# A change to a kernel

A Trainium2 kernel in raw Bass for eight cores. Each change is traced through the code before it is run; then its result is given, and at the end why.

## The inputs

From the reference program:

~~~python
D_MODEL = 1024
BATCH = 8
SEQ = 2048
DEPTH = 2
CHUNK = 64
PLE_DIM = 256
EPS = 1e-6
HG_HEADS = 4
HG_DK = 128
HG_DV = 128
HG_WIDTH = HG_HEADS * HG_DK
CONV_WIDTH = 512
CONV_K = 31
D_FF = 2816
FFN_CONV_K = 3
COL_Q = HG_WIDTH
COL_F = HG_WIDTH
COL_I = HG_HEADS * HG_DV
COL_OG = HG_HEADS * HG_DV
COL_GLU = 2 * CONV_WIDTH
COL_GATE = 2 * D_MODEL
SPLITS = tuple(int(v) for v in np.cumsum([COL_Q, COL_F, COL_I, COL_OG, COL_GLU, D_MODEL]))
IN_COLS = COL_Q + COL_F + COL_I + COL_OG + COL_GLU + COL_GATE
kernel_name = "hybrid_hgrn2_conformer_convffn_ple"
def setup_inputs(seed: int = 0) -> dict:
    key = jax.random.key(seed)
    ks = iter(jax.random.split(key, 32))
    nrm = lambda shape, scale: jax.random.normal(next(ks), shape, jnp.float32) * scale
    gain = lambda shape: 1.0 + nrm(shape, 0.01)
    return {
        "x": nrm((BATCH, SEQ, D_MODEL), 1.0),
        "p": nrm((DEPTH, BATCH, SEQ, PLE_DIM), 1.0),
        "g_mix": gain((DEPTH, D_MODEL)),
        "w_in": nrm((DEPTH, D_MODEL, IN_COLS), D_MODEL ** -0.5),
        "hg_lb_logits": nrm((DEPTH, HG_WIDTH), 0.5),
        "hg_norm_g": gain((DEPTH, HG_DV)),
        "w_br_a": nrm((DEPTH, HG_HEADS * HG_DV, D_MODEL), (HG_HEADS * HG_DV) ** -0.5),
        "b_glu": nrm((DEPTH, COL_GLU), 0.01),
        "conv_w": nrm((DEPTH, CONV_K, CONV_WIDTH), CONV_K ** -0.5),
        "conv_b": nrm((DEPTH, CONV_WIDTH), 0.01),
        "ln_g": gain((DEPTH, CONV_WIDTH)),
        "ln_b": nrm((DEPTH, CONV_WIDTH), 0.01),
        "w_br_b": nrm((DEPTH, CONV_WIDTH, D_MODEL), CONV_WIDTH ** -0.5),
        "w_out": nrm((DEPTH, D_MODEL, D_MODEL), D_MODEL ** -0.5),
        "g_ffn": gain((DEPTH, D_MODEL)),
        "w_up": nrm((DEPTH, D_MODEL, 2 * D_FF), D_MODEL ** -0.5),
        "ffn_conv_w": nrm((DEPTH, FFN_CONV_K, 2 * D_FF), FFN_CONV_K ** -0.5),
        "ffn_conv_b": nrm((DEPTH, 2 * D_FF), 0.01),
        "w_down": nrm((DEPTH, D_FF, D_MODEL), D_FF ** -0.5),
        "g_ple": gain((DEPTH, D_MODEL)),
        "w_ple_gate": nrm((DEPTH, D_MODEL, D_MODEL), D_MODEL ** -0.5),
        "w_ple_proj": nrm((DEPTH, PLE_DIM, D_MODEL), PLE_DIM ** -0.5),
        "g_final": gain((D_MODEL,)),
    }
~~~

## The kernel

This version passes the check below. Parts that the changes do not touch are left out, as marked.

~~~python
from contextlib import ExitStack
import numpy as np
import concourse.bass as bass
import concourse.mybir as mybir
from concourse.bass_utils import run_bass_kernel_spmd
F32 = mybir.dt.float32
BF16 = mybir.dt.bfloat16
AF = mybir.ActivationFunctionType
ALU = mybir.AluOpType
D = 1024
SEQ = 2048
T = 1024
NHALF = 2
DEPTH = 2
EPS = 1e-6
DFF = 2816
PH = 4
NG = 16
NLAG = 9
TAU = T // PH
HALO = NLAG - 1
NCOL = 280
C_GMIX, C_GFFN, C_GPLE, C_GFIN, C_HGN, C_BGLU, C_CB, C_LNG, C_LNB, C_FW, C_FB, C_LG0, C_LG1 = (
    0, 8, 16, 24, 32, 33, 41, 57, 73, 89, 221, 265, 269)
NCONST = 128 + 128 + 512 + 32 + 128
ARENA = 77824
NSLOT = 5
class Tl:
    __slots__ = ("ap", "w", "r", "dsem", "dcnt", "name", "dead")
    def __init__(self, ap, name=""):
        self.ap = ap
        self.w = None
        self.r = {}
        self.dsem = None
        self.dcnt = 0
        self.name = name
        self.dead = False
class Bank:
    __slots__ = ("ap", "parts")
    def __init__(self, ap, parts):
        self.ap = ap
        self.parts = parts
def _flat(ts):
    for t in ts:
        if isinstance(t, Bank):
            for p_ in t.parts:
                yield p_
        else:
            yield t
class Prog:
    ENG = ("pe", "act", "dve", "pool", "sp")
    def __init__(self, nc, es):
        self.nc = nc
        self.es = es
        self.q = {e: [] for e in self.ENG}
        self.cnt = {e: 0 for e in self.ENG}
        self.sem = {e: es.enter_context(nc.semaphore("s_" + e)) for e in self.ENG}
        self.seen = {e: {} for e in self.ENG}
        self.nsem = 0
    def new_sem(self):
        self.nsem += 1
        return self.es.enter_context(self.nc.semaphore("d%d" % self.nsem))
    def _wait(self, eng, deps):
        for k, v in deps.items():
            if self.seen[eng].get(k, 0) >= v:
                continue
            self.seen[eng][k] = v
            sem = self.sem[k] if isinstance(k, str) else k
            self.q[eng].append(lambda e, sem=sem, v=v: e.wait_ge(sem, v))
    def _deps(self, eng, reads, writes):
        deps = {}
        def add(k, v):
            if v > deps.get(k, 0):
                deps[k] = v
# ... lines 75 to 86 left out
        return deps
    def op(self, eng, fn, reads=(), writes=(), inc=True):
        self._wait(eng, self._deps(eng, reads, writes))
        if inc:
            self.cnt[eng] += 1
            c = self.cnt[eng]
            sem = self.sem[eng]
            self.q[eng].append(lambda e, fn=fn, sem=sem: fn(e).then_inc(sem, 1))
        else:
            c = self.cnt[eng] + 1
# ... lines 97 to 100 left out
        for t in _flat(writes):
            t.w = (eng, c)
            t.r = {}
    def dma(self, eng, fn, out_t=None, in_t=None, sem_t=None):
        reads = [in_t] if in_t is not None else []
        writes = [out_t] if out_t is not None else []
        self._wait(eng, self._deps(eng, reads, writes))
        st = out_t if out_t is not None else sem_t
        if st.dsem is None:
            st.dsem = self.new_sem()
        st.dcnt += 16
        sem, v = st.dsem, st.dcnt
        self.q[eng].append(lambda e, fn=fn, sem=sem: fn(e).then_inc(sem, 16))
        if out_t is not None:
            out_t.w = (sem, v)
            out_t.r = {}
        if in_t is not None:
            in_t.r[sem] = v
    def dmas(self, fns, out_t, ins=()):
        for eng in sorted({e for e, _ in fns}):
# ... lines 121 to 124 left out
        for eng, fn in fns:
            out_t.dcnt += 16
            self.q[eng].append(lambda e, fn=fn, sem=sem: fn(e).then_inc(sem, 16))
        out_t.w = (sem, out_t.dcnt)
        out_t.r = {}
# ... lines 130 to 134 left out
        def _(e):
            for f in q["pe"]:
                f(e)
        @block.scalar
        def _(e):
            for f in q["act"]:
                f(e)
        @block.vector
        def _(e):
            for f in q["dve"]:
                f(e)
        @block.gpsimd
        def _(e):
            for f in q["pool"]:
                f(e)
        @block.sync
        def _(e):
            for f in q["sp"]:
                f(e)
def build_nc(n_layers=DEPTH):
    nc = bass.Bass("TRN2", target_bir_lowering=False)
    dr = {}
    def din(name, shape):
        dr[name] = nc.dram_tensor(name, list(shape), F32, kind="ExternalInput").ap()
        return dr[name]
    xT = din("xT", [D, SEQ])
    pT = din("pT", [DEPTH, 256, SEQ])
    cvec_d = din("cvec", [DEPTH, 128, NCOL])
    const_d = din("consts", [128, NCONST])
    cwv_d = din("cwv", [DEPTH, 128, NG * NLAG * PH])
    w_in = din("w_in", [DEPTH, D, 5120])
    w_br_a = din("w_br_a", [DEPTH, 512, D])
    w_br_b = din("w_br_b", [DEPTH, 512, D])
    w_out = din("w_out", [DEPTH, D, D])
    w_up = din("w_up", [DEPTH, D, 2 * DFF])
    w_down = din("w_down", [DEPTH, DFF, D])
    w_pg = din("w_ple_gate", [DEPTH, D, D])
    w_pp = din("w_ple_proj", [DEPTH, 256, D])
    scr_u = [nc.dram_tensor("scr_u%d" % i, [128, T], BF16, kind="Internal").ap() for i in range(4)]
    scr_n = nc.dram_tensor("scr_n", [4, 128, T], BF16, kind="Internal").ap()
    outT = nc.dram_tensor("outT", [D, SEQ], F32, kind="ExternalOutput").ap()
    with ExitStack() as es:
        x_sb = es.enter_context(nc.sbuf_tensor("x_sb", [128, 8, SEQ], F32))
        h_sb = es.enter_context(nc.sbuf_tensor("h_sb", [128, 8, T], BF16))
        ws_sb = es.enter_context(nc.sbuf_tensor("ws_sb", [128, NSLOT, 4096], BF16))
        ar = es.enter_context(nc.sbuf_tensor("arena", [128, ARENA // 2], BF16))
        cv_sb = es.enter_context(nc.sbuf_tensor("cv_sb", [128, DEPTH, NCOL], F32))
        ident_sb = es.enter_context(nc.sbuf_tensor("ident", [128, 128], BF16))
        ones_sb = es.enter_context(nc.sbuf_tensor("ones", [128, 128], BF16))
        mask_sb = es.enter_context(nc.sbuf_tensor("mask", [128, 128], F32))
        smask_sb = es.enter_context(nc.sbuf_tensor("smask", [128, 512], F32))
        S32_sb = es.enter_context(nc.sbuf_tensor("S32", [128, 512], F32))
        uhalo_sb = es.enter_context(nc.sbuf_tensor("uhalo", [128, NG, HALO], BF16))
        cwv_sb = es.enter_context(nc.sbuf_tensor("cwv_sb", [128, DEPTH, NG, NLAG * PH], BF16))
        i32_sb = es.enter_context(nc.sbuf_tensor("i32", [128, 32], BF16))
        ones4_sb = es.enter_context(nc.sbuf_tensor("ones4", [128, 128], BF16))
        stash_sb = es.enter_context(nc.sbuf_tensor("stash", [128, 44, 2], BF16))
        lb_sb = es.enter_context(nc.sbuf_tensor("lb", [128, 4, 4], F32))
        lbc_sb = es.enter_context(nc.sbuf_tensor("lbc", [128, 2, 4], F32))
        hsm_sb = es.enter_context(nc.sbuf_tensor("hsm", [128, 3, 32], F32))
        lbs_sb = es.enter_context(nc.sbuf_tensor("lbs", [128, 2, 2, 4], F32))
        pss = [es.enter_context(nc.psum_tensor("ps%d" % i, [128, 1024], F32)) for i in range(4)]
        P = Prog(nc, es)
        block = es.enter_context(nc.Block())
        xt = [[[Tl(x_sb[:, kc, hf * T + t_ * 512:hf * T + (t_ + 1) * 512], "x%d_%d_%d" % (kc, hf, t_)) for t_ in range(2)]
               for hf in range(NHALF)] for kc in range(8)]
        xs = [[Bank(x_sb[:, kc, hf * T:(hf + 1) * T], xt[kc][hf]) for hf in range(NHALF)] for kc in range(8)]
        h = [[Tl(h_sb[:, kc, t_ * 512:(t_ + 1) * 512], "h%d_%d" % (kc, t_)) for t_ in range(2)] for kc in range(8)]
        slots = [Tl(ws_sb[:, i, :], "slot%d" % i) for i in range(NSLOT)]
        cv = [Tl(cv_sb[:, l, :], "cv%d" % l) for l in range(DEPTH)]
        ident = Tl(ident_sb[:], "ident")
        ones = Tl(ones_sb[:], "ones")
        mask = Tl(mask_sb[:], "mask")
        smask = Tl(smask_sb[:], "smask")
        S32 = Tl(S32_sb[:], "S32")
        uhalo = Tl(uhalo_sb[:], "uhalo")
        su_t = [Tl(scr_u[i], "scr_u%d" % i) for i in range(4)]
        sn_t = [Tl(scr_n[i], "scr_n%d" % i) for i in range(4)]
        cwv = [Tl(cwv_sb[:, l], "cwv%d" % l) for l in range(DEPTH)]
        i32 = Tl(i32_sb[:], "i32")
        ones4 = Tl(ones4_sb[:], "ones4")
        stash = Tl(stash_sb[:], "stash")
        lbt = Tl(lb_sb[:], "lb")
        lbc = Tl(lbc_sb[:], "lbc")
        elc = Tl(hsm_sb[:, 0, :], "elc")
        emc = Tl(hsm_sb[:, 1, :], "emc")
        mm_ = Tl(hsm_sb[:, 2, :], "m")
        lbs = Tl(lbs_sb[:], "lbs")
        bank_t = [Tl(pss[i // 2][:, (i % 2) * 512:(i % 2 + 1) * 512], "bank%d" % i) for i in range(8)]
        bank1 = [Bank(t.ap, (t,)) for t in bank_t]
        bank2 = [Bank(pss[k][:, :], (bank_t[2 * k], bank_t[2 * k + 1])) for k in range(4)]
        ring = {"one": list(range(8)), "two": [0, 1, 2, 3], "i1": 0, "i2": 0}
        def set_banks(one, two):
            ring["one"], ring["two"], ring["i1"], ring["i2"] = list(one), list(two), 0, 0
        def ps():
            t = bank1[ring["one"][ring["i1"] % len(ring["one"])]]
            ring["i1"] += 1
            return t
        def ps2():
            t = bank2[ring["two"][ring["i2"] % len(ring["two"])]]
            ring["i2"] += 1
            return t
        live = []
        def AR(off, nbytes, dtype=BF16, name=""):
            assert off % 4 == 0 and nbytes % 4 == 0 and off + nbytes <= ARENA, (name, off, nbytes)
            v = ar[:, off // 2:(off + nbytes) // 2]
            if dtype == F32:
                v = v.bitcast(F32)
            t = Tl(v, name)
            keep = []
            for (o, e_, old) in live:
                if o < off + nbytes and off < e_:
                    old.dead = True
                    for k, val in old.r.items():
                        if t.r.get(k, 0) < val:
                            t.r[k] = val
                    if old.w:
                        k, val = old.w
                        if t.r.get(k, 0) < val:
                            t.r[k] = val
                else:
                    keep.append((o, e_, old))
            live[:] = keep
            live.append((off, off + nbytes, t))
            return t
        def mm(out_t, out_ap, l_t, l_ap, r_t, r_ap, start, stop, inc):
            P.op("pe", lambda e: e.matmul(out_ap, l_ap, r_ap, start=start, stop=stop),
                 reads=[l_t, r_t], writes=[out_t], inc=inc)
        def act(out_t, out_ap, in_t, in_ap, func, bias=None, scale=None, rd=()):
            kw = {}
            if bias is not None:
                kw["bias"] = bias
            if scale is not None:
                kw["scale"] = scale
            P.op("act", lambda e: e.activation(out=out_ap, in_=in_ap, func=func, **kw),
                 reads=[in_t] + list(rd), writes=[out_t])
        def tt(out_t, out_ap, a_t, a_ap, b_t, b_ap, op, eng="dve"):
            P.op(eng, lambda e: e.tensor_tensor(out=out_ap, in0=a_ap, in1=b_ap, op=op),
                 reads=[a_t, b_t], writes=[out_t])
        def stt(out_t, out_ap, a_t, a_ap, scalar, b_t, b_ap, op0, op1, rd=()):
            P.op("dve", lambda e: e.scalar_tensor_tensor(out=out_ap, in0=a_ap, scalar=scalar, in1=b_ap, op0=op0, op1=op1),
                 reads=[a_t, b_t] + list(rd), writes=[out_t])
        def ts(out_t, out_ap, a_t, a_ap, s1, s2, op0, op1=None, rd=(), eng="dve"):
            if op1 is None:
                P.op(eng, lambda e: e.tensor_scalar(out=out_ap, in0=a_ap, scalar1=s1, scalar2=None, op0=op0),
                     reads=[a_t] + list(rd), writes=[out_t])
            else:
                P.op(eng, lambda e: e.tensor_scalar(out=out_ap, in0=a_ap, scalar1=s1, scalar2=s2, op0=op0, op1=op1),
                     reads=[a_t] + list(rd), writes=[out_t])
        def cp(out_t, out_ap, in_t, in_ap, eng="dve"):
            P.op(eng, lambda e: e.tensor_copy(out=out_ap, in_=in_ap), reads=[in_t], writes=[out_t])
        def mset(t, ap, val, eng="dve"):
            P.op(eng, lambda e: e.memset(ap, val), writes=[t])
        blocks = []
        wstate = {"emitted": 0, "released": -1}
        def wadd(fns):
            blocks.append(fns)
            return len(blocks) - 1
        def w_emit_upto(n):
            while wstate["emitted"] < min(n + 1, len(blocks)):
                i = wstate["emitted"]
                st = slots[i % NSLOT]
                P.dmas([("pool", lambda e, fn=fn, st=st: fn(e, st.ap)) for fn in blocks[i]], st)
                wstate["emitted"] += 1
        def wtile(i):
            assert i < wstate["emitted"], (i, wstate)
            assert i > wstate["released"]
            return slots[i % NSLOT]
        def wrel(i):
            assert i == wstate["released"] + 1, (i, wstate)
            wstate["released"] = i
            w_emit_upto(i + NSLOT)
        def blk_k(src, l, k, c0, ncol):
            def fn(e, sap):
                return e.dma_start(out=sap[:, 0:k * ncol].rearrange("p (k n) -> p k n", k=k),
                                   in_=src[l, :, c0:c0 + ncol].rearrange("(k p) n -> p k n", p=128))
            return fn
        def blk_br(l, c0):
            def fa(e, sap):
                return e.dma_start(out=sap[:, 0:2048].rearrange("p (k n) -> p k n", k=4),
                                   in_=w_br_a[l, :, c0:c0 + 512].rearrange("(k p) n -> p k n", p=128))
            def fb(e, sap):
                return e.dma_start(out=sap[:, 2048:4096].rearrange("p (k n) -> p k n", k=4),
                                   in_=w_br_b[l, :, c0:c0 + 512].rearrange("(k p) n -> p k n", p=128))
            return [fa, fb]
        def blk_wd(l, kh, c0):
            def fn(e, sap):
                return e.dma_start(out=sap[:, 0:2816].rearrange("p (k n) -> p k n", k=11),
                                   in_=w_down[l, kh * 1408:(kh + 1) * 1408, c0:c0 + 256].rearrange("(k p) n -> p k n", p=128))
            return fn
        def plan_pass(l, stages):
            W = {}
# ... lines 327 to 348 left out
        plans = {}
# ... lines 350 to 358 left out
        def load_x(hf, t_):
            c0 = hf * T + t_ * 512
            for kc in range(8):
                P.dma("sp", lambda e, kc=kc: e.dma_start(out=xt[kc][hf][t_].ap, in_=xT[kc * 128:(kc + 1) * 128, c0:c0 + 512]),
                      out_t=xt[kc][hf][t_])
# ... lines 364 to 379 left out
        def lb_ap(l, hd):
            return lbs.ap[:, l, 1, hd:hd + 1], lbs.ap[:, l, 0, hd:hd + 1], lbs
        NSCR = 65536
        def norm_steps(l, hf, gcol, dst, act_only):
            nsq = [AR(NSCR + i * 1024, 1024, BF16, "nsq%d" % i) for i in range(8)]
            nrs = [AR(NSCR + 8192 + i * 2048, 2048, F32, "nrs%d" % i) for i in range(2)]
            ss = [None, None]
            def squares(t_):
                for kc in range(8):
                    xk = xt[kc][hf][t_]
                    if act_only or kc % 2 == 0:
                        act(nsq[kc], nsq[kc].ap, xk, xk.ap, AF.Square)
                    else:
                        tt(nsq[kc], nsq[kc].ap, xk, xk.ap, xk, xk.ap, ALU.mult)
            def sums(t_):
                ss[t_] = ps()
                for kc in range(8):
                    mm(ss[t_], ss[t_].ap, ones, ones.ap, nsq[kc], nsq[kc].ap, kc == 0, kc == 7, True)
            def root(t_):
                act(nrs[t_], nrs[t_].ap, ss[t_], ss[t_].ap, AF.Ln, bias=EPS, scale=1.0 / D)
                act(nrs[t_], nrs[t_].ap, nrs[t_], nrs[t_].ap, AF.Exp, scale=-0.5)
            def scaled(t_, k0):
                for kc in range(k0, k0 + 4):
                    stt(dst[kc][t_], dst[kc][t_].ap, xt[kc][hf][t_], xt[kc][hf][t_].ap, cv[l].ap[:, gcol + kc:gcol + kc + 1],
                        nrs[t_], nrs[t_].ap, ALU.mult, ALU.mult, rd=[cv[l]])
            squares(0)
            yield
            sums(0)
            squares(1)
            yield
            sums(1)
            root(0)
            root(1)
            yield
            scaled(0, 0)
            yield
            scaled(0, 4)
            yield
            scaled(1, 0)
            yield
            scaled(1, 4)
            yield
        def weave(main, side):
            for _ in main:
                if side is not None:
                    next(side, None)
            if side is not None:
                for _ in side:
                    pass
        def kview(st, k, ncol):
            return st.ap[:, 0:k * ncol].rearrange("p (k n) -> p k n", k=k)
        def mixer(l, hf, W):
            cvl = cv[l]
            set_banks(range(8), range(4))
            sog = [AR(c * 1024, 1024, BF16, "sog%d" % c) for c in range(8)]
            sogv = ar[:, 0:4096].rearrange("p (c h t) -> p c h t", c=8, h=4)
            CB = 16384
            QT = [AR(CB + c * 3072, 1024, BF16, "QT%d" % c) for c in range(8)]
            KT = [AR(CB + c * 3072 + 1024, 1024, BF16, "KT%d" % c) for c in range(8)]
            Vtok = [AR(CB + c * 3072 + 2048, 1024, BF16, "V%d" % c) for c in range(8)]
            qkv = ar[:, CB // 2:CB // 2 + 12288].rearrange("p (c x h t) -> p c x h t", c=8, x=3, h=4)
            Ktok = [AR(40960 + i * 1024, 1024, BF16, "Ktok%d" % i) for i in range(2)]
            Sb2 = [AR(43008 + i * 1024, 1024, BF16, "Sb%d" % i) for i in range(2)]
            smT = [AR(45056 + i * 1024, 1024, BF16, "smT%d" % i) for i in range(2)]
            Sp = [S32, AR(47104, 2048, F32, "Sp1")]
            osq_ = [AR(49152 + i * 1024, 1024, BF16, "osq%d" % i) for i in range(2)]
            osd = AR(51200, 2048, F32, "osd")
            ot_ = [AR(53248 + i * 2048, 2048, F32, "ot%d" % i) for i in range(2)]
            for i in range(2):
                mset(smT[i], smT[i].ap.rearrange("p (h v) -> p h v", h=4)[64:128, :, 0:64], 0.0)
            tmp = [[AR(57344 + (s * 5 + i) * 2048, 2048, F32, "tmp%d_%d" % (s, i)) for i in range(5)] for s in range(2)]
            elc3 = elc.ap.rearrange("p (h c) -> p h c", h=4)
            emc3 = emc.ap.rearrange("p (h c) -> p h c", h=4)
            m3 = mm_.ap.rearrange("p (h c) -> p h c", h=4)
            if hf == 0:
                mset(S32, S32.ap, 0.0)
            wf, wq = wtile(W["f"]), wtile(W["q"])
            wfv, wqv = kview(wf, 8, 512), kview(wq, 8, 512)
            wv, wg = wtile(W["v"]), wtile(W["og"])
            wvv, wgv = kview(wv, 8, 512), kview(wg, 8, 512)
            def gate_mm(hd, t_, which):
                hs = slice(hd * 128, (hd + 1) * 128)
                p_ = ps()
                for kc in range(8):
                    x_ = h[kc][t_]
                    if which == "v":
                        mm(p_, p_.ap, x_, x_.ap[:, hs], wv, wvv[:, kc, :], kc == 0, kc == 7, kc == 7)
                    else:
                        w_, wv_ = {"f": (wf, wfv), "q": (wq, wqv), "og": (wg, wgv)}[which]
                        mm(p_, p_.ap, w_, wv_[:, kc, hs], x_, x_.ap, kc == 0, kc == 7, kc == 7)
                return p_
            def gate_ev(hd, t_, pf, pq, pv, pz):
                lb_a, oml_a, lb_t = lb_ap(l, hd)
                A, G, B, C, Fq = tmp[hd % 2]
                cs = slice(t_ * 4, (t_ + 1) * 4)
                j = t_ * 4 + hd
                act(A, A.ap, pf, pf.ap, AF.Tanh, scale=0.5)
                act(Fq, Fq.ap, pq, pq.ap, AF.Silu)
                act(Bank(None, sog[cs]), sogv[:, cs, hd, :], pz, pz.ap.rearrange("p (c t) -> p c t", c=4), AF.Silu)
                ts(A, A.ap, A, A.ap, oml_a, lb_a, ALU.mult, ALU.add, rd=[lb_t])
                cp(Vtok[j], Vtok[j].ap, pv, pv.ap)
                ts(G, G.ap, A, A.ap, -1.0, 1.0, ALU.mult, ALU.add)
            def gate_ph2(hd, t_):
                A, G, B, C, Fq = tmp[hd % 2]
                cs = slice(t_ * 4, (t_ + 1) * 4)
                four = lambda t: t.ap.rearrange("p (c t) -> p c t", c=4)
                act(B, B.ap, A, A.ap, AF.Ln)
                P.op("dve", lambda e, C=C, B=B: e.tensor_tensor_scan(out=C.ap, data0=smask.ap, data1=B.ap, initial=0.0,
                                                                     op0=ALU.mult, op1=ALU.add),
                     reads=[smask, B], writes=[C])
                cp(mm_, m3[:, hd, cs], C, C.ap[:, 63::128])
                act(emc, emc3[:, hd, cs], mm_, m3[:, hd, cs], AF.Exp)
                tt(C, four(C), C, four(C), mm_, m3[:, hd, cs].unsqueeze(2).to_broadcast([128, 4, 128]), ALU.subtract)
                act(B, B.ap, C, C.ap, AF.Exp)
                act(A, A.ap, C, C.ap, AF.Exp, scale=-1.0)
                cp(elc, elc3[:, hd, cs], B, B.ap[:, 127::128])
                tt(Bank(None, QT[cs]), qkv[:, cs, 0, hd, :], Fq, four(Fq), B, four(B), ALU.mult)
                tt(Bank(None, KT[cs]), qkv[:, cs, 1, hd, :], G, four(G), A, four(A), ALU.mult)
            for t_ in range(2):
                for hp_ in range(2):
                    hds = (2 * hp_, 2 * hp_ + 1)
                    last = t_ == 1 and hp_ == 1
                    if last:
                        pt = {}
                        for nm in ("f", "q", "v", "og"):
                            for hd in hds:
                                pt[hd, nm] = gate_mm(hd, t_, nm)
                            wrel(W[nm])
                        for hd in hds:
                            gate_ev(hd, t_, *[pt[hd, nm] for nm in ("f", "q", "v", "og")])
                    else:
                        for hd in hds:
                            gate_ev(hd, t_, *[gate_mm(hd, t_, nm) for nm in ("f", "q", "v", "og")])
                    for hd in hds:
                        gate_ph2(hd, t_)
            us = [AR(8192 + i * 2048, 2048, BF16, "us%d" % i) for i in range(2)]
            sgt = [AR(12288 + i * 2048, 2048, F32, "sgt%d" % i) for i in range(2)]
            UW = TAU + HALO
            uP = [AR(57344 + cc * 4 * UW * 2, 4 * UW * 2, BF16, "uP%d" % cc) for cc in range(4)]
            uPv = [t.ap.rearrange("p (q t) -> p q t", q=4) for t in uP]
            NDG = 4
            dgP = [AR(65792 + i * 2304, 2304, BF16, "dgP%d" % i) for i in range(NDG)]
            wa, wb = wtile(W["glua"]), wtile(W["glub"])
            wav, wbv = kview(wa, 8, 512), kview(wb, 8, 512)
            uc32 = [None] * 4
            lnst = {}
            def build_dg(g):
                d = dgP[g % NDG]
                tt(d, d.ap.rearrange("p (m c) -> p m c", c=32), i32, i32.ap.unsqueeze(1).to_broadcast([128, NLAG * PH, 32]),
                   cwv[l], cwv[l].ap[:, g, :].unsqueeze(2).to_broadcast([128, NLAG * PH, 32]), ALU.mult,
                   eng="pool" if g % 2 == 0 else "dve")
            def to_phases(cc):
                P.dma("sp", lambda e: e.dma_start(out=su_t[cc].ap, in_=us[cc % 2].ap), out_t=su_t[cc], in_t=us[cc % 2])
                src = su_t[cc].ap.rearrange("(q c) (f t) -> f c q t", q=4, f=PH)
                P.dmas([("sp", lambda e, f_=f_: e.dma_start(out=uPv[cc][32 * f_:32 * f_ + 32, :, HALO:UW], in_=src[f_]))
                        for f_ in range(PH)], uP[cc], [su_t[cc]])
            def fill_steps():
                set_banks((2, 3, 4, 5, 6, 7), ())
                for cc in range(4):
                    if hf == 0:
                        mset(uP[cc], uPv[cc][:, :, 0:HALO], 0.0)
                    else:
                        cp(uP[cc], uPv[cc][:, :, 0:HALO], uhalo, uhalo.ap[:, 4 * cc:4 * cc + 4, :])
                for cc in range(4):
                    usv = us[cc % 2].ap.rearrange("p (f t) -> p f t", f=PH)
                    for t_ in range(2):
                        if cc == 1 and t_ == 1:
                            set_banks((5, 6, 7), ())
                        pg = ps()
                        for kc in range(8):
                            mm(pg, pg.ap, wb, wbv[:, kc, cc * 128:(cc + 1) * 128], h[kc][t_], h[kc][t_].ap, kc == 0, kc == 7, kc == 7)
                        sg = sgt[t_]
                        act(sg, sg.ap, pg, pg.ap, AF.Sigmoid, bias=cvl.ap[:, C_BGLU + 4 + cc:C_BGLU + 5 + cc], rd=[cvl])
                        yield
                        pa = ps()
                        for kc in range(8):
                            mm(pa, pa.ap, wa, wav[:, kc, cc * 128:(cc + 1) * 128], h[kc][t_], h[kc][t_].ap, kc == 0, kc == 7, kc == 7)
                        stt(us[cc % 2], usv[:, :, t_ * 128:(t_ + 1) * 128],
                            pa, pa.ap.rearrange("p (t f) -> p f t", f=PH), cvl.ap[:, C_BGLU + cc:C_BGLU + cc + 1],
                            sg, sg.ap.rearrange("p (t f) -> p f t", f=PH), ALU.add, ALU.mult, rd=[cvl])
                        if cc >= 2:
                            build_dg((cc - 2) * 2 + t_)
                        yield
                    to_phases(cc)
                wrel(W["glub"])
                wrel(W["glua"])
                for g2 in range(NG // 2):
                    cc = g2 // 2
                    pc = ps()
                    if uc32[cc] is None:
                        uc32[cc] = AR(CB + cc * 4096, 4096, F32, "uc32_%d" % cc)
                    for j in range(2):
                        g = 2 * g2 + j
                        q_ = g % 4
                        d = dgP[g % NDG]
                        for m in range(NLAG):
                            mm(pc, pc.ap[:, j * TAU:(j + 1) * TAU], d, d.ap[:, m * 128:(m + 1) * 128],
                               uP[cc], uPv[cc][:, q_, HALO - m:HALO - m + TAU], m == 0, m == NLAG - 1, m == NLAG - 1)
                        act(uc32[cc], uc32[cc].ap[:, q_ * TAU:(q_ + 1) * TAU], pc, pc.ap[:, j * TAU:(j + 1) * TAU], AF.Identity,
                            bias=cvl.ap[:, C_CB + g:C_CB + g + 1], rd=[cvl])
                        if g + NDG < NG:
                            build_dg(g + NDG)
                    if hf == 0 and g2 % 2 == 1:
                        cp(uhalo, uhalo.ap[:, 4 * cc:4 * cc + 4, :], uP[cc], uPv[cc][:, :, TAU:UW])
                    yield
                ucb = [AR(8192 + i * 2048, 2048, BF16, "ucb%d" % i) for i in range(2)]
                sqb = [AR(12288 + i * 2048, 2048, BF16, "sqb%d" % i) for i in range(2)]
                p1, p2 = bank1[6], bank1[7]
                for cc in range(4):
                    cp(ucb[cc % 2], ucb[cc % 2].ap, uc32[cc], uc32[cc].ap)
                    act(sqb[cc % 2], sqb[cc % 2].ap, uc32[cc], uc32[cc].ap, AF.Square)
                    for src_, dst_ in ((ucb[cc % 2], p1), (sqb[cc % 2], p2)):
                        for q_ in range(4):
                            mm(dst_, dst_.ap[:, 0:TAU], ones4, ones4.ap, src_, src_.ap[:, q_ * TAU:(q_ + 1) * TAU],
                               cc == 0 and q_ == 0, cc == 3 and q_ == 3, q_ == 3)
                    yield
                mt, vt = AR(75008, 1024, F32, "mt"), AR(76032, 1024, F32, "vt")
                act(mt, mt.ap, p1, p1.ap[:, 0:TAU], AF.Identity, scale=1.0 / 512)
                tt(vt, vt.ap, mt, mt.ap, mt, mt.ap, ALU.mult)
                stt(vt, vt.ap, p2, p2.ap[:, 0:TAU], 1.0 / 512, vt, vt.ap, ALU.mult, ALU.subtract)
                act(vt, vt.ap, vt, vt.ap, AF.Ln, bias=EPS)
                act(vt, vt.ap, vt, vt.ap, AF.Exp, scale=-0.5)
                lnst["mt"], lnst["vt"] = mt, vt
            p_tr, p_sc, p_kv, p_o, p_ss = bank1[0:5]
            p_trb = p_tr.ap.bitcast(BF16)
            def rec_steps():
                h3 = lambda ap: ap.rearrange("p (h v) -> p h v", h=4)
                def keys(c):
                    kt = Ktok[c % 2]
                    for hd in range(4):
                        hs = slice(hd * 128, (hd + 1) * 128)
                        P.op("pe", lambda e, hs=hs: e.transpose(p_trb[:, hs], KT[c].ap[:, hs], ident.ap),
                             reads=[KT[c], ident], writes=[p_tr], inc=(hd == 3))
                    act(kt, kt.ap, p_tr, p_trb[:, 0:512], AF.Copy)
                    for hd in range(4):
                        b0 = hd * 128
                        mm(p_sc, p_sc.ap[:, b0 + 64:b0 + 128], KT[c], KT[c].ap[:, b0:b0 + 128], QT[c], QT[c].ap[:, b0 + 64:b0 + 128],
                           True, True, False)
                        mm(p_sc, p_sc.ap[0:64, b0:b0 + 64], KT[c], KT[c].ap[:, b0:b0 + 64], QT[c], QT[c].ap[:, b0:b0 + 64],
                           True, True, hd == 3)
                    sm, sm3, sc3 = smT[c % 2], h3(smT[c % 2].ap), h3(p_sc.ap)
                    tt(sm, sm3[:, :, 64:128], p_sc, sc3[:, :, 64:128],
                       mask, mask.ap[:, 64:128].unsqueeze(1).to_broadcast([128, 4, 64]), ALU.mult)
                    tt(sm, sm3[0:64, :, 0:64], p_sc, sc3[0:64, :, 0:64],
                       mask, mask.ap[0:64, 0:64].unsqueeze(1).to_broadcast([64, 4, 64]), ALU.mult)
                def outer(c):
                    kt = Ktok[c % 2]
                    for hd in range(4):
                        hs = slice(hd * 128, (hd + 1) * 128)
                        mm(p_kv, p_kv.ap[:, hs], kt, kt.ap[:, hs], Vtok[c], Vtok[c].ap[:, hs], True, True, hd == 3)
                    a_, b_ = Sp[c % 2], Sp[(c + 1) % 2]
                    tt(b_, b_.ap, p_kv, p_kv.ap, a_, a_.ap, ALU.add)
                    tt(b_, h3(b_.ap), b_, h3(b_.ap), elc, elc3[:, :, c:c + 1].to_broadcast([128, 4, 128]), ALU.mult)
                    if c < 7:
                        tt(b_, h3(b_.ap), b_, h3(b_.ap), emc, emc3[:, :, c + 1:c + 2].to_broadcast([128, 4, 128]), ALU.mult)
                        act(Sb2[(c + 1) % 2], Sb2[(c + 1) % 2].ap, b_, b_.ap, AF.Copy)
                def rows(c):
                    Sb, sm = Sb2[c % 2], smT[c % 2]
                    for hd in range(4):
                        hs = slice(hd * 128, (hd + 1) * 128)
                        mm(p_o, p_o.ap[:, hs], Vtok[c], Vtok[c].ap[:, hs], sm, sm.ap[:, hs], True, False, False)
                        mm(p_o, p_o.ap[:, hs], Sb, Sb.ap[:, hs], QT[c], QT[c].ap[:, hs], False, True, hd == 3)
                    act(osq_[c % 2], osq_[c % 2].ap, p_o, p_o.ap, AF.Square)
                    stt(ot_[c % 2], ot_[c % 2].ap, p_o, p_o.ap, cvl.ap[:, C_HGN:C_HGN + 1], sog[c], sog[c].ap, ALU.mult, ALU.mult, rd=[cvl, osq_[c % 2]])
                def scale(c):
                    mm(p_ss, p_ss.ap, ones, ones.ap, osq_[c % 2], osq_[c % 2].ap, True, True, True)
                    act(osd, osd.ap, p_ss, p_ss.ap, AF.Ln, bias=EPS, scale=1.0 / 128)
                    act(osd, osd.ap, osd, osd.ap, AF.Exp, scale=-0.5)
                    tt(sog[c], sog[c].ap, ot_[c % 2], ot_[c % 2].ap, osd, osd.ap, ALU.mult)
                tt(S32, h3(S32.ap), S32, h3(S32.ap), emc, emc3[:, :, 0:1].to_broadcast([128, 4, 128]), ALU.mult)
                act(Sb2[0], Sb2[0].ap, S32, S32.ap, AF.Copy)
                keys(0)
                yield
                outer(0)
                yield
                for c in range(8):
                    if c + 1 < 8:
                        keys(c + 1)
                    yield
                    rows(c)
                    yield
                    if c + 1 < 8:
                        outer(c + 1)
                    yield
                    scale(c)
                    yield
            rec = rec_steps()
            n_side = 34
            n_main = 28
            lead = 4
            done = 0
            for i, _ in enumerate(fill_steps()):
                while done * (n_main - lead) < (i + 1 - lead) * n_side:
                    next(rec, None)
                    done += 1
            for _ in rec:
                pass
            un = [AR(57344 + cc * 2048, 2048, BF16, "un%d" % cc) for cc in range(4)]
            ucs = AR(8192, 8192, BF16, "ucs")
            def ln_apply(cc):
                mt, vt = lnst["mt"], lnst["vt"]
                v3 = uc32[cc].ap.rearrange("p (q t) -> p q t", q=4)
                tt(uc32[cc], v3, uc32[cc], v3, mt, mt.ap.unsqueeze(1).to_broadcast([128, 4, TAU]), ALU.subtract)
                tt(uc32[cc], v3, uc32[cc], v3, vt, vt.ap.unsqueeze(1).to_broadcast([128, 4, TAU]), ALU.mult)
                for q_ in range(4):
                    g = 4 * cc + q_
                    act(un[cc], un[cc].ap[:, q_ * TAU:(q_ + 1) * TAU], uc32[cc], v3[:, q_, :], AF.Silu,
                        bias=cvl.ap[:, C_LNB + g:C_LNB + g + 1], scale=cvl.ap[:, C_LNG + g:C_LNG + g + 1], rd=[cvl])
                P.dma("sp", lambda e: e.dma_start(out=sn_t[cc].ap, in_=un[cc].ap), out_t=sn_t[cc], in_t=un[cc])
            def to_channels():
                src = scr_n.rearrange("k (f c) (q t) -> q c k f t", f=PH, q=4)
                dst = ar[:, 4096:8192].rearrange("p (k f t) -> p k f t", k=4, f=PH)
                P.dmas([("sp", lambda e, q_=q_: e.dma_start(out=dst[32 * q_:32 * q_ + 32], in_=src[q_])) for q_ in range(4)], ucs, sn_t)
# ... lines 693 to 769 left out
        def ple_in(l, hf):
            pbt = AR(45056 + hf * 4096, 4096, BF16, "pb%d" % hf)
            pbv = pbt.ap.rearrange("p (k n) -> p k n", k=2)
            P.dma("pool", lambda e: e.dma_start(out=pbv, in_=pT[l, :, hf * T:(hf + 1) * T].rearrange("(k p) n -> p k n", p=128)), out_t=pbt)
            return pbt, pbv
        def ffn(l, hf, W, pb):
# ... lines 776 to 778 left out
            ZW = 1028
# ... lines 780 to 785 left out
            def ffn_finish(j):
                par = j % 2
                sg = sgt[par]
                ag, av = a1[par][0], a1[par][1]
                act(sg, sg.ap, ag, ag.ap, AF.Silu)
                tt(actT[j], actT[j].ap, av, av.ap, sg, sg.ap, ALU.mult)
# ... lines 792 to 855 left out
        def alt_h():
            tiles = [[None, None] for _ in range(8)]
            for kc in range(8):
                for t_ in range(2):
                    tiles[kc][t_] = AR(16384 + kc * 2048 + t_ * 1024, 1024, BF16, "hp%d_%d" % (kc, t_))
            return tiles
        def ple(l, hf, W, h, pbt, pbv):
            set_banks((6, 7), (0, 1, 2))
            sg2 = [AR(i * 4096, 4096, F32, "psg%d" % i) for i in range(2)]
            tp2 = [AR(8192 + i * 4096, 4096, F32, "ptp%d" % i) for i in range(2)]
            for ob in range(2):
                wg_, wp_ = wtile(W["pg%d" % ob]), wtile(W["pp%d" % ob])
                wgv, wpv = kview(wg_, 8, 512), kview(wp_, 2, 512)
                for oi in range(4):
                    oc = ob * 4 + oi
                    os_ = slice(oi * 128, (oi + 1) * 128)
                    sg, tp = sg2[oi % 2], tp2[oi % 2]
                    pg = ps2()
                    for t_ in range(2):
                        sl = slice(t_ * 512, (t_ + 1) * 512)
                        for kc in range(8):
                            mm(pg, pg.ap[:, sl], wg_, wgv[:, kc, os_], h[kc][t_], h[kc][t_].ap, kc == 0, kc == 7, kc == 7)
                    pp = ps2()
                    for t_ in range(2):
                        sl = slice(t_ * 512, (t_ + 1) * 512)
                        for kc in range(2):
                            mm(pp, pp.ap[:, sl], wp_, wpv[:, kc, os_], pbt, pbv[:, kc, sl], kc == 0, kc == 1, kc == 1)
                    act(sg, sg.ap, pg, pg.ap, AF.Sigmoid)
                    tt(tp, tp.ap, sg, sg.ap, pp, pp.ap, ALU.mult)
                    tt(xs[oc][hf], xs[oc][hf].ap, tp, tp.ap, xs[oc][hf], xs[oc][hf].ap, ALU.add)
                    yield
                wrel(W["pg%d" % ob])
                wrel(W["pp%d" % ob])
        out_tiles = []
        def final_steps(hf):
# ... lines 891 to 908 left out
            for t_ in range(2):
                for kc in range(8):
# ... lines 911 to 914 left out
                    dst = outT[kc * 128:(kc + 1) * 128, hf * T + t_ * 512:hf * T + (t_ + 1) * 512]
                    P.dma("sp", lambda e, o=o, dst=dst: e.dma_start(out=dst, in_=o.ap), in_t=o, sem_t=o)
                    if kc % 4 == 3:
                        yield
        set_banks(range(8), range(4))
        for _ in norm_steps(0, 0, C_GMIX, h, False):
            pass
        P._wait("sp", {"act": P.cnt["act"]})
        load_x(1, 0)
        load_x(1, 1)
        P.dma("pool", lambda e: e.dma_start(out=i32.ap, in_=const_d[:, 768:800]), out_t=i32)
        P.dma("pool", lambda e: e.dma_start(out=ones4.ap, in_=const_d[:, 800:928]), out_t=ones4)
        for l in range(DEPTH):
            P.dma("pool", lambda e, l=l: e.dma_start(out=cwv[l].ap.rearrange("p g m -> p (g m)"), in_=cwv_d[l, :, :]), out_t=cwv[l])
        w_emit_upto(wstate["released"] + NSLOT)
        for l in range(n_layers):
            weave(mixer(l, 0, plans[(l, "mix", 0)]), norm_steps(l, 1, C_GMIX, h, True))
            weave(mixer(l, 1, plans[(l, "mix", 1)]), norm_steps(l, 0, C_GFFN, h, True))
            pb = [None, None]
            weave(ffn(l, 0, plans[(l, "ffn", 0)], pb), norm_steps(l, 1, C_GFFN, h, True))
            weave(ffn(l, 1, plans[(l, "ffn", 1)], pb), norm_steps(l, 0, C_GPLE, h, True))
            hp = alt_h()
            weave(ple(l, 0, plans[(l, "ple", 0)], h, *pb[0]), norm_steps(l, 1, C_GPLE, hp, True))
            if l + 1 < n_layers:
                nxt = norm_steps(l + 1, 0, C_GMIX, h, True)
            else:
                nxt = final_steps(0)
            weave(ple(l, 1, plans[(l, "ple", 1)], hp, *pb[1]), nxt)
        set_banks(range(8), range(4))
        for _ in final_steps(1):
            pass
        P._wait("sp", {t.dsem: t.dcnt for t in out_tiles})
        P.run(block)
    return nc
def _cvec(inp):
    cv = np.zeros((DEPTH, 128, NCOL), np.float32)
    f = lambda a: np.asarray(a, np.float32)
    for l in range(DEPTH):
        cv[l, :, C_GMIX:C_GMIX + 8] = f(inp["g_mix"])[l].reshape(8, 128).T
        cv[l, :, C_GFFN:C_GFFN + 8] = f(inp["g_ffn"])[l].reshape(8, 128).T
        cv[l, :, C_GPLE:C_GPLE + 8] = f(inp["g_ple"])[l].reshape(8, 128).T
        cv[l, :, C_GFIN:C_GFIN + 8] = f(inp["g_final"]).reshape(8, 128).T
        cv[l, :, C_HGN] = f(inp["hg_norm_g"])[l]
        cv[l, :, C_BGLU:C_BGLU + 8] = f(inp["b_glu"])[l].reshape(8, 128).T
        for col, name in ((C_CB, "conv_b"), (C_LNG, "ln_g"), (C_LNB, "ln_b")):
            cv[l, :, col:col + NG] = np.tile(f(inp[name])[l].reshape(NG, 32).T, (PH, 1))
# ... lines 961 to 965 left out
def _cwv(inp):
    w = np.asarray(inp["conv_w"], np.float32)
    out = np.zeros((DEPTH, PH, 32, NG, NLAG, PH), np.float32)
    for m in range(NLAG):
        for a in range(PH):
            for b in range(PH):
                d = PH * m + b - a
                if 0 <= d <= 30:
                    out[:, a, :, :, m, b] = w[:, 30 - d, :].reshape(DEPTH, NG, 32).transpose(0, 2, 1)
    return out.reshape(DEPTH, 128, NG * NLAG * PH)
def _consts():
# ... lines 977 to 984 left out
    c[:, 768:800] = np.tile(np.eye(32, dtype=np.float32), (PH, 1))
    c[:, 800:928] = np.kron(np.eye(PH, dtype=np.float32), np.ones((32, 32), np.float32))
    return c
_NC_CACHE = {}
# ... lines 989 to 998 left out
    cwv = _cwv(inp)
# ... lines 1000 to 1014 left out
~~~

## The check

Each version is built for the chip and then run in the instruction-level simulator with its race detector on. The run must end, and the outputs must be finite and agree with the reference within bounds. A version can fail by a data race, a semaphore race, a deadlock, NaN or inf, wrong values, a read of memory that it has not written, or a refusal by the build. The simulator fills memory that was never written with NaN and refuses most reads of bytes that still belong to an earlier tile.

## Change 1, to the kernel above

~~~diff
--- before.py
+++ after.py
@@ -171,6 +171,8 @@
     w_pg = din("w_ple_gate", [DEPTH, D, D])
     w_pp = din("w_ple_proj", [DEPTH, 256, D])
     scr_u = [nc.dram_tensor("scr_u%d" % i, [128, T], BF16, kind="Internal").ap() for i in range(4)]
+    scr_dg = [[nc.dram_tensor("scr_dg%d_%d" % (l, g), [128, NLAG * 128], BF16, kind="Internal").ap() for g in range(NG)]
+              for l in range(DEPTH)]
     scr_n = nc.dram_tensor("scr_n", [4, 128, T], BF16, kind="Internal").ap()
     outT = nc.dram_tensor("outT", [D, SEQ], F32, kind="ExternalOutput").ap()
     with ExitStack() as es:
@@ -209,6 +211,7 @@
         S32 = Tl(S32_sb[:], "S32")
         uhalo = Tl(uhalo_sb[:], "uhalo")
         su_t = [Tl(scr_u[i], "scr_u%d" % i) for i in range(4)]
+        dg_t = [[Tl(scr_dg[l][g], "scr_dg%d_%d" % (l, g)) for g in range(NG)] for l in range(DEPTH)]
         sn_t = [Tl(scr_n[i], "scr_n%d" % i) for i in range(4)]
         cwv = [Tl(cwv_sb[:, l], "cwv%d" % l) for l in range(DEPTH)]
         i32 = Tl(i32_sb[:], "i32")
@@ -426,6 +429,18 @@
             if side is not None:
                 for _ in side:
                     pass
+        def build_taps(l, g, d, eng):
+            tt(d, d.ap.rearrange("p (m c) -> p m c", c=32), i32, i32.ap.unsqueeze(1).to_broadcast([128, NLAG * PH, 32]),
+               cwv[l], cwv[l].ap[:, g, :].unsqueeze(2).to_broadcast([128, NLAG * PH, 32]), ALU.mult, eng=eng)
+        def taps_ahead(l, side):
+            ring_ = [AR(53280 + i * 2304, 2304, BF16, "tap%d" % i) for i in range(4)]
+            for g in range(NG):
+                d = ring_[g % 4]
+                build_taps(l, g, d, "dve")
+                P.dma("sp", lambda e, d=d, g=g: e.dma_start(out=dg_t[l][g].ap, in_=d.ap), out_t=dg_t[l][g], in_t=d)
+                if g % 2 == 1:
+                    next(side, None)
+                    yield
         def kview(st, k, ncol):
             return st.ap[:, 0:k * ncol].rearrange("p (k n) -> p k n", k=k)
         def mixer(l, hf, W):
@@ -443,7 +458,7 @@
             smT = [AR(45056 + i * 1024, 1024, BF16, "smT%d" % i) for i in range(2)]
             Sp = [S32, AR(47104, 2048, F32, "Sp1")]
             osq_ = [AR(49152 + i * 1024, 1024, BF16, "osq%d" % i) for i in range(2)]
-            osd = AR(51200, 2048, F32, "osd")
+            osd = [AR(51200, 2048, F32, "osd0"), None]
             ot_ = [AR(53248 + i * 2048, 2048, F32, "ot%d" % i) for i in range(2)]
             for i in range(2):
                 mset(smT[i], smT[i].ap.rearrange("p (h v) -> p h v", h=4)[64:128, :, 0:64], 0.0)
@@ -488,10 +503,12 @@
                                                                      op0=ALU.mult, op1=ALU.add),
                      reads=[smask, B], writes=[C])
                 cp(mm_, m3[:, hd, cs], C, C.ap[:, 63::128])
+                yield
+                tt(C, four(C), C, four(C), mm_, m3[:, hd, cs].unsqueeze(2).to_broadcast([128, 4, 128]), ALU.subtract)
                 act(emc, emc3[:, hd, cs], mm_, m3[:, hd, cs], AF.Exp)
-                tt(C, four(C), C, four(C), mm_, m3[:, hd, cs].unsqueeze(2).to_broadcast([128, 4, 128]), ALU.subtract)
                 act(B, B.ap, C, C.ap, AF.Exp)
                 act(A, A.ap, C, C.ap, AF.Exp, scale=-1.0)
+                yield
                 cp(elc, elc3[:, hd, cs], B, B.ap[:, 127::128])
                 tt(Bank(None, QT[cs]), qkv[:, cs, 0, hd, :], Fq, four(Fq), B, four(B), ALU.mult)
                 tt(Bank(None, KT[cs]), qkv[:, cs, 1, hd, :], G, four(G), A, four(A), ALU.mult)
@@ -510,8 +527,10 @@
                     else:
                         for hd in hds:
                             gate_ev(hd, t_, *[gate_mm(hd, t_, nm) for nm in ("f", "q", "v", "og")])
-                    for hd in hds:
-                        gate_ph2(hd, t_)
+                    gens = [gate_ph2(hd, t_) for hd in hds]
+                    for _ in range(3):
+                        for g_ in gens:
+                            next(g_, None)
             us = [AR(8192 + i * 2048, 2048, BF16, "us%d" % i) for i in range(2)]
             sgt = [AR(12288 + i * 2048, 2048, F32, "sgt%d" % i) for i in range(2)]
             UW = TAU + HALO
@@ -522,12 +541,15 @@
             wa, wb = wtile(W["glua"]), wtile(W["glub"])
             wav, wbv = kview(wa, 8, 512), kview(wb, 8, 512)
             uc32 = [None] * 4
+            osd[1] = AR(75008, 2048, F32, "osd1")
             lnst = {}
-            def build_dg(g):
+            def get_dg(g):
                 d = dgP[g % NDG]
-                tt(d, d.ap.rearrange("p (m c) -> p m c", c=32), i32, i32.ap.unsqueeze(1).to_broadcast([128, NLAG * PH, 32]),
-                   cwv[l], cwv[l].ap[:, g, :].unsqueeze(2).to_broadcast([128, NLAG * PH, 32]), ALU.mult,
-                   eng="pool" if g % 2 == 0 else "dve")
+                if l == 0 and hf == 0:
+                    build_taps(l, g, d, "pool" if g % 2 == 0 else "dve")
+                    P.dma("sp", lambda e: e.dma_start(out=dg_t[l][g].ap, in_=d.ap), out_t=dg_t[l][g], in_t=d)
+                else:
+                    P.dma("sp", lambda e: e.dma_start(out=d.ap, in_=dg_t[l][g].ap), out_t=d, in_t=dg_t[l][g])
             def to_phases(cc):
                 P.dma("sp", lambda e: e.dma_start(out=su_t[cc].ap, in_=us[cc % 2].ap), out_t=su_t[cc], in_t=us[cc % 2])
                 src = su_t[cc].ap.rearrange("(q c) (f t) -> f c q t", q=4, f=PH)
@@ -558,7 +580,7 @@
                             pa, pa.ap.rearrange("p (t f) -> p f t", f=PH), cvl.ap[:, C_BGLU + cc:C_BGLU + cc + 1],
                             sg, sg.ap.rearrange("p (t f) -> p f t", f=PH), ALU.add, ALU.mult, rd=[cvl])
                         if cc >= 2:
-                            build_dg((cc - 2) * 2 + t_)
+                            get_dg((cc - 2) * 2 + t_)
                         yield
                     to_phases(cc)
                 wrel(W["glub"])
@@ -575,10 +597,13 @@
                         for m in range(NLAG):
                             mm(pc, pc.ap[:, j * TAU:(j + 1) * TAU], d, d.ap[:, m * 128:(m + 1) * 128],
                                uP[cc], uPv[cc][:, q_, HALO - m:HALO - m + TAU], m == 0, m == NLAG - 1, m == NLAG - 1)
+                    for j in range(2):
+                        g = 2 * g2 + j
+                        q_ = g % 4
                         act(uc32[cc], uc32[cc].ap[:, q_ * TAU:(q_ + 1) * TAU], pc, pc.ap[:, j * TAU:(j + 1) * TAU], AF.Identity,
                             bias=cvl.ap[:, C_CB + g:C_CB + g + 1], rd=[cvl])
                         if g + NDG < NG:
-                            build_dg(g + NDG)
+                            get_dg(g + NDG)
                     if hf == 0 and g2 % 2 == 1:
                         cp(uhalo, uhalo.ap[:, 4 * cc:4 * cc + 4, :], uP[cc], uPv[cc][:, :, TAU:UW])
                     yield
@@ -593,7 +618,7 @@
                             mm(dst_, dst_.ap[:, 0:TAU], ones4, ones4.ap, src_, src_.ap[:, q_ * TAU:(q_ + 1) * TAU],
                                cc == 0 and q_ == 0, cc == 3 and q_ == 3, q_ == 3)
                     yield
-                mt, vt = AR(75008, 1024, F32, "mt"), AR(76032, 1024, F32, "vt")
+                mt, vt = AR(65792, 1024, F32, "mt"), AR(66816, 1024, F32, "vt")
                 act(mt, mt.ap, p1, p1.ap[:, 0:TAU], AF.Identity, scale=1.0 / 512)
                 tt(vt, vt.ap, mt, mt.ap, mt, mt.ap, ALU.mult)
                 stt(vt, vt.ap, p2, p2.ap[:, 0:TAU], 1.0 / 512, vt, vt.ap, ALU.mult, ALU.subtract)
@@ -632,7 +657,7 @@
                     tt(b_, h3(b_.ap), b_, h3(b_.ap), elc, elc3[:, :, c:c + 1].to_broadcast([128, 4, 128]), ALU.mult)
                     if c < 7:
                         tt(b_, h3(b_.ap), b_, h3(b_.ap), emc, emc3[:, :, c + 1:c + 2].to_broadcast([128, 4, 128]), ALU.mult)
-                        act(Sb2[(c + 1) % 2], Sb2[(c + 1) % 2].ap, b_, b_.ap, AF.Copy)
+                        cp(Sb2[(c + 1) % 2], Sb2[(c + 1) % 2].ap, b_, b_.ap)
                 def rows(c):
                     Sb, sm = Sb2[c % 2], smT[c % 2]
                     for hd in range(4):
@@ -642,12 +667,16 @@
                     act(osq_[c % 2], osq_[c % 2].ap, p_o, p_o.ap, AF.Square)
                     stt(ot_[c % 2], ot_[c % 2].ap, p_o, p_o.ap, cvl.ap[:, C_HGN:C_HGN + 1], sog[c], sog[c].ap, ALU.mult, ALU.mult, rd=[cvl, osq_[c % 2]])
                 def scale(c):
-                    mm(p_ss, p_ss.ap, ones, ones.ap, osq_[c % 2], osq_[c % 2].ap, True, True, True)
-                    act(osd, osd.ap, p_ss, p_ss.ap, AF.Ln, bias=EPS, scale=1.0 / 128)
-                    act(osd, osd.ap, osd, osd.ap, AF.Exp, scale=-0.5)
-                    tt(sog[c], sog[c].ap, ot_[c % 2], ot_[c % 2].ap, osd, osd.ap, ALU.mult)
+                    for i in range(2):
+                        p_, o_ = (p_ss, p_tr)[i], osd[i]
+                        mm(p_, p_.ap, ones, ones.ap, osq_[i], osq_[i].ap, True, True, True)
+                        act(o_, o_.ap, p_, p_.ap, AF.Ln, bias=EPS, scale=1.0 / 128)
+                        act(o_, o_.ap, o_, o_.ap, AF.Exp, scale=-0.5)
+                def rooted(c):
+                    for i in range(2):
+                        tt(sog[c + i], sog[c + i].ap, ot_[i], ot_[i].ap, osd[i], osd[i].ap, ALU.mult)
                 tt(S32, h3(S32.ap), S32, h3(S32.ap), emc, emc3[:, :, 0:1].to_broadcast([128, 4, 128]), ALU.mult)
-                act(Sb2[0], Sb2[0].ap, S32, S32.ap, AF.Copy)
+                cp(Sb2[0], Sb2[0].ap, S32, S32.ap)
                 keys(0)
                 yield
                 outer(0)
@@ -655,16 +684,21 @@
                 for c in range(8):
                     if c + 1 < 8:
                         keys(c + 1)
-                    yield
+                        if c > 0 and c % 2 == 0:
+                            rooted(c - 2)
+                        yield
                     rows(c)
                     yield
                     if c + 1 < 8:
                         outer(c + 1)
-                    yield
-                    scale(c)
-                    yield
+                        yield
+                    if c % 2 == 1:
+                        scale(c - 1)
+                        yield
+                rooted(6)
+                yield
             rec = rec_steps()
-            n_side = 34
+            n_side = 29
             n_main = 28
             lead = 4
             done = 0
@@ -932,7 +966,10 @@
             weave(mixer(l, 1, plans[(l, "mix", 1)]), norm_steps(l, 0, C_GFFN, h, True))
             pb = [None, None]
             weave(ffn(l, 0, plans[(l, "ffn", 0)], pb), norm_steps(l, 1, C_GFFN, h, True))
-            weave(ffn(l, 1, plans[(l, "ffn", 1)], pb), norm_steps(l, 0, C_GPLE, h, True))
+            side = norm_steps(l, 0, C_GPLE, h, True)
+            weave(ffn(l, 1, plans[(l, "ffn", 1)], pb), taps_ahead(l + 1, side) if l + 1 < n_layers else side)
+            for _ in side:
+                pass
             hp = alt_h()
             weave(ple(l, 0, plans[(l, "ple", 0)], h, *pb[0]), norm_steps(l, 1, C_GPLE, hp, True))
             if l + 1 < n_layers:
~~~

### Trace

1. The diff, hunk by hunk.
   - `scr_dg`, `dg_t`: 32 DRAM tensors [128,1152] BF16, with one tile each.
   - `build_taps`, `taps_ahead`: a four-slot ring at arena 53280 + 2304i, built on DVE and stored by SP; it also steps the norm.
   - `osd`: now a pair, the second at 75008..77056.
   - `gate_ph2`: now a generator of three parts, two heads interleaved.
   - `get_dg`: builds and stores for l=0, hf=0; loads otherwise.
   - The conv matmuls of two groups now precede both evictions.
   - `mt`, `vt`: moved to 65792 and 66816.
   - `Sb2` copies: ACT to DVE.
   - `scale`/`rooted`: work on pairs, using banks 4 and 0; `n_side` 34 to 29.
   - Driver: `taps_ahead(1, side)` woven into ffn(0,1), then `side` is drained.

2. Are new operands legal? The ring ends at 53280+9216 = 62496 and `osd1` at 77056, under 77824. The SP DMAs move BF16 to BF16 between SBUF and DRAM. DVE copies F32 `b_` into BF16 SBUF. Named `dg_t` writers add 32 semaphores, and the loaded `dgP` tiles add 3 mixers × 4 = 12. The Trainium skill gives 256 per core; the full original count includes left-out lines, but the printed users come to roughly a hundred. Nothing printed exceeds the limit.

3. `gate_ph2`: `for _ in range(3)` runs part one, part two, then the tail to StopIteration, so nothing is dropped. `mm_` slices for two heads differ, and `tmp[hd % 2]` differs. `elc` reads B after the exponentials. Closed.

4. Recurrence count: 2 opening segments, 7×3 for c=0..6, 1 for rows(7), 4 scales and 1 final `rooted` make 29. The fill yields are 16+8+4 = 28. Both constants agree.

5. Does `uc32[cc]` kill a chunk still needed? Segments done before g2=0,2,4,6 are 15, 17, 20 and 22.
   - `uc32[0]` covers chunk 0 and QT[1]; rows(1) is segment 7.
   - `uc32[1]` reaches KT[2]; rows(2) is 11.
   - `uc32[2]` reaches chunk 3; rows(3) is 14.
   - `uc32[3]` reaches QT[5]; rows(5) is 21, and 22 are done. Closed by one segment.

6. Paired scale: for c=1, rows(0) and rows(1) have filled `osq_` and `ot_`; scale(0) reads both slots of `osq_`. `rooted(0)` comes at c=2 before rows(2) rewrites `ot_[0]`. The last is `rooted(6)`. Bank 0 was evacuated by `act(kt, ...)` before the F32 matmul, and the next transpose waits for the Ln read, since both name `p_tr`. Each matmul opens with start. Closed.

7. `get_dg` loads: `in_t=dg_t[l][g]` waits for the store's count 16, and `out_t=d` waits for PE readers; the matmul then waits for the load's own semaphore. Reloads 16, 32, 48, 64 are separated by PE's reads. Lambdas hold `d`, `g` per call. For dgP0, `uP3` (63680..65792) has already removed tmp 4 (Fq of slot 0); dgP0 inherits tmp 5, whose last DVE read (KT of head 3) follows Fq's last read on DVE. Closed.

8. That case exposes a property of `AR`: a new tile overlapping part of an old one removes the old from `live` wholly, so a later tile over the remaining bytes inherits nothing. Does it matter for the stores in mixer(0,0)? `mt` takes dgP0's reader and `vt` follows `mt`. The following `nsq` squares are all on ACT; nsq2, nsq4 and nsq7 inherit the stores of 13, 14 and 15 before later ACT writes to the tails. Ordered, so far as printed allocations show.

9. The tap ring: where does it lie during ffn(0,1)? The ffn allocations and yields are left out, so its overlap with ffn tiles cannot be tested. Within the ring, g=0 writes slot 0 and g=4 waits for `d.r`, the store of g=0. The last stores are g=12..15 from
   - ring0 53280..55584,
   - ring1 55584..57888,
   - ring2 57888..60192,
   - ring3 60192..62496.
   Each has one reader, the semaphore of `dg_t[1][g]`.

10. Who next allocates there? ple uses 0..16384, `hp` 16384..32768, `pb` 45056..53248 and norm 65536 upward. So it is mixer(1,0). `ot_[0]` takes ring0. `ot_[1]`, 55296..57344, takes ring1 and removes it. tmp[0][0] = A, 57344..59392, takes ring2. tmp[0][1] = G, 59392..61440, takes ring3 and removes it. tmp[0][2] = B, 61440..63488, inherits nothing from ring3, though ring3 extends to 62496.

11. Is the ACT write of B ordered after store g=15 by another route? B is written by `act(B, B.ap, A, A.ap, AF.Ln)`. It waits for `ts(A, ...)` on DVE. The wait on store 15 belongs to G's writer, `ts(G, ...)`, which DVE issues after `ts(A)` and `cp(Vtok[j])`. ACT's count for A is therefore two short of G's. In between, ACT runs head 1's Tanh and two Silus, which depend on PE; eight banks serve two heads' four products, so no bank forces a wait on DVE. Nothing printed makes ACT wait on G. The next wait on `dg_t[1][15]` elsewhere is SP's load in this same mixer, later.

12. Could earlier DMA waits cover it? A's ACT write waits for store 14, which precedes 15 on SP, so it says nothing about 15. The Trainium skill's DMA page says only the full completion semaphore shows a transfer is done and that issue on a queue is no completion order. Thus bytes 61440..62496 are read by store 15 and written by ACT's Ln with no order between them. A similar gap exists for ring1's tail, 57344..57888: A's ACT write waits on 14 but not 13. That one has partial cover from the strongly ordered increments, which land after earlier writes of the same SDMA engine; the g=15 gap has none.

13. How does time bear on it? Two ple passes lie between, so values would very likely be right, and the taps reaching DRAM intact. A detector working on ordering still sees two accesses that nothing orders.

14. Weighing: counts, lifetimes, banks and loads close. The fault found is the lost dependency on ring3's tail, with ring1's tail second. Left-out ffn lines could hide a collision with the ring, but no printed line shows one. The forecast is a data race between the store of tap 15 and the first write of B in mixer(1,0).

Verdict before the run: it fails with a data race (chance of passing: 30 in 100).

### Result

The version failed with a data race.

~~~text
RaceCondition: Single-core race (core 0)
WRITE(arena) without proper synchronization with prior op READ(arena) that updates d102 to 16, but this WRITE only waited on d102 >= 0. The prior op is SDMA packets on HWDGE queue of SP (qSPDynamicHW) engines 0,1,2,3,4,5,6,7,8,9,10,11,12,13,14,15 (#139 on engine 0).
Prior Instruction I-18894 :  SP DMACopy out=[dt.bfloat16@scr_dg1_15_set:[[1152, 128], [1, 1152]]] in=[dt.bfloat16@arena_set+30096:[[38912, 128], [1, 1152]]] queue=qSPDynamicHW mode=Copy oob_is_err=True cce_op=AluOpType.bypass single_packet=False ant_dge_precooked=True  update:S[d102]+=16
Current Instruction I-13026 : ACT Activation out=[dt.float32@arena_set+15360:[[19456, 128], [1, 512]]] in=[dt.float32@arena_set+14336:[[19456, 128], [1, 512]], 0, 1, 0] func=ActivationFunctionType.Ln  update:S[s_act]++1
~~~

## Trying a fix

Steps 10 to 12 found it: d102 counts the SP store to scr_dg1_15 from arena element 30096, byte 60192; ACT's Ln writes B at float 15360, byte 61440. AR must retain uncovered remnants of old tiles; this also mends ring1 and every other partial overlap.

~~~diff
--- before.py
+++ after.py
@@ -256,4 +256,8 @@
                         if t.r.get(k, 0) < val:
                             t.r[k] = val
+                    if o < off:
+                        keep.append((o, off, old))
+                    if off + nbytes < e_:
+                        keep.append((off + nbytes, e_, old))
                 else:
                     keep.append((o, e_, old))
~~~

G will leave ring3's range 61440..62496 in live, so B inherits the store's count of 16 and ACT waits for d102; A likewise inherits ring1's tail. No address, tile or semaphore is added. The extra waits name accesses already emitted, so a deadlock is unlikely. Left-out ffn lines or a fault later in the second layer remain the main risk. Chance of passing: 87 in 100.

The patched version passed the check.

The pass bears out the cause. The second remainder branch cures the fault, since it keeps 61440..62496 in `live` when G takes ring3; the first branch keeps bytes below a new tile, where no run showed a fault. The patched version was not run on a chip. One reading is corrected: "this also mends ring1". That tail was already ordered, since A waited for store 14, which follows store 13 on the same rings, so its new wait is redundant there. Each remainder carries the old tile's whole history, so a later tile over it can inherit waits that it does not need.

## Why change 1 failed

Where no other route orders the accesses, a tile's record must stay in `live` for each byte that no later tile has taken, because `AR` is where a new tile gets its waits on older tiles of the arena. `AR` dropped such records before the change too, but no tap store read these bytes then.

On a chip the overwrite is equally unordered: by the Trainium skill's DMA page only the full increment shows a DMA done. The distance in the program makes corruption unlikely; not run.

The trace in hindsight. The forecast was right, and step 10 decided it: "B, 61440..63488, inherits nothing from ring3", with step 11 excluding another route to ACT.



Step 12, and step 14 after it, are false on one point: ring1's tail is not a second gap. Stores 13 and 14 have the same shape and run on the same SP queue. Within each ring a later packet's write comes after an earlier packet's read, so A's wait for store 14 covers store 13's read of 57344..57888 fully, not partly. The message agrees: A's Tanh comes before B's Ln on ACT, yet the Ln is the write it names.

Steps 2, 8 and 9 leaned partly on left-out lines.

To carry over. When a change adds accesses of arena tiles, by DMA or by an engine, split each tile by every later allocation over it and check that each piece's first writer, not just the first piece's, is ordered after those accesses, by a wait that it inherits or by another route.
